# Weight hi/lo splitting in project_block moved from Vector and GpSimd to Scalar and Vector

A Trainium2 kernel in raw Bass, reviewed for correctness before it was run.

## The reference

~~~python
import math
import numpy as np
import jax
import jax.numpy as jnp
from jax import lax
D_MODEL = 1024
BATCH = 1
SEQ = 512
DEPTH = 1
CHUNK = 64
EPS = 1e-6
ADA_PARTS = 6
M_HEADS = 4
M_HEAD_DIM = 256
M_WIDTH = M_HEADS * M_HEAD_DIM
CONV_WIDTH = 4
F_BIAS_LO = 3.0
F_BIAS_HI = 6.0
D_HEADS = 4
D_QK_DIM = 128
D_V_DIM = 2 * D_QK_DIM
D_QK_WIDTH = D_HEADS * 2 * D_QK_DIM
D_V_WIDTH = D_HEADS * D_V_DIM
Q_BLOCK = 128
IN_WIDTH = 2 * M_WIDTH + M_WIDTH + M_WIDTH + 2 * M_HEADS + 2 * D_QK_WIDTH + D_V_WIDTH + 2 * D_MODEL
P_HEADS = 8
N_KEYS = 128
N_EXPERTS = N_KEYS * N_KEYS
P_TOPK = 16
P_QUERY_DIM = 256
P_HALF = P_QUERY_DIM // 2
P_TOKEN_BLOCK = 128
kernel_name = "hybrid_mlstm_diffattn_peer_block"
def rms_norm(x, gain):
    xf = x.astype(jnp.float32)
    y = xf * lax.rsqrt(jnp.mean(xf * xf, axis=-1, keepdims=True) + EPS)
    return (y * gain.astype(jnp.float32)).astype(x.dtype)
def lambda_init(layer):
    return 0.8 - 0.6 * math.exp(-0.3 * layer)
def causal_depthwise_conv(x, w, b):
    y = lax.conv_general_dilated(
        x, w[:, None, :].astype(x.dtype), window_strides=(1,),
        padding=[(CONV_WIDTH - 1, 0)], dimension_numbers=("NWC", "WIO", "NWC"),
        feature_group_count=x.shape[-1])
    return y + b.astype(x.dtype)
def mlstm_chunkwise(q, k, v, log_i, log_f):
    B, H, S, Dh = q.shape
    nc = S // CHUNK
    def to_chunks(t):
        return jnp.moveaxis(t.reshape(B, H, nc, CHUNK, *t.shape[3:]), 2, 0)
    causal = jnp.tril(jnp.ones((CHUNK, CHUNK), dtype=bool))
    def step(carry, inp):
        C, n, m = carry
        qb, kb, vb, lib, lfb = inp
        b = jnp.cumsum(lfb, axis=-1)
        a = b + m[..., None]
        d = jnp.where(causal, b[..., :, None] - b[..., None, :] + lib[..., None, :], -jnp.inf)
        m_t = jnp.maximum(a, jnp.max(d, axis=-1))
        w_inter = jnp.exp(a - m_t)
        s = jnp.einsum("bhtd,bhsd->bhts", qb, kb) * jnp.exp(d - m_t[..., None])
        num = jnp.einsum("bhts,bhsd->bhtd", s, vb) + w_inter[..., None] * jnp.einsum("bhvk,bhtk->bhtv", C, qb)
        den = jnp.sum(s, axis=-1) + w_inter * jnp.einsum("bhk,bhtk->bht", n, qb)
        h = num / jnp.maximum(jnp.abs(den), jnp.exp(-m_t))[..., None]
        m_new = m_t[..., -1]
        g_prev = jnp.exp(b[..., -1] + m - m_new)
        g_s = jnp.exp(b[..., -1:] - b + lib - m_new[..., None])
        C_new = g_prev[..., None, None] * C + jnp.einsum("bhs,bhsv,bhsk->bhvk", g_s, vb, kb)
        n_new = g_prev[..., None] * n + jnp.einsum("bhs,bhsk->bhk", g_s, kb)
        return (C_new, n_new, m_new), h
    init = (jnp.zeros((B, H, Dh, Dh), jnp.float32),
            jnp.zeros((B, H, Dh), jnp.float32),
            jnp.zeros((B, H), jnp.float32))
    xs = (to_chunks(q), to_chunks(k), to_chunks(v), to_chunks(log_i), to_chunks(log_f))
    _, hs = lax.scan(step, init, xs)
    return jnp.moveaxis(hs, 0, 2).reshape(B, H, S, Dh)
def diff_attention(q, k, v, lam):
    B, S, H, _, dqk = q.shape
    nqb = S // Q_BLOCK
    scale = dqk ** -0.5
    key_chunk = jnp.arange(S) // CHUNK
    q_blocks = jnp.moveaxis(q.reshape(B, nqb, Q_BLOCK, H, 2, dqk), 1, 0)
    def block(args):
        qb, blk = args
        q_chunk = (blk * Q_BLOCK + jnp.arange(Q_BLOCK)) // CHUNK
        mask = key_chunk[None, :] <= q_chunk[:, None]
        s = jnp.einsum("bqhcd,bkhcd->bhcqk", qb, k).astype(jnp.float32) * scale
        p = jax.nn.softmax(jnp.where(mask, s, -jnp.inf), axis=-1)
        a = p[:, :, 0] - lam * p[:, :, 1]
        return jnp.einsum("bhqk,bkhd->bqhd", a.astype(v.dtype), v)
    out = lax.map(block, (q_blocks, jnp.arange(nqb)))
    return jnp.moveaxis(out, 0, 1).reshape(B, S, H, v.shape[-1])
def hybrid_mixer(h, lam_init, w_in, b_if, conv_w, conv_b, m_head_gain, lam_q1, lam_k1, lam_q2, lam_k2,
                 d_head_gain, w_br_m, w_br_d, w_out):
    B, S, _ = h.shape
    proj = h @ w_in
    sizes = (2 * M_WIDTH, M_WIDTH, M_WIDTH, 2 * M_HEADS, D_QK_WIDTH, D_QK_WIDTH, D_V_WIDTH, D_MODEL, D_MODEL)
    m_qk, m_v, m_o, m_if, d_q, d_k, d_v, g_m, g_d = jnp.split(proj, np.cumsum(sizes)[:-1].tolist(), axis=-1)
    m_qk = jax.nn.silu(causal_depthwise_conv(m_qk, conv_w, conv_b))
    mq, mk = jnp.split(m_qk, 2, axis=-1)
    def heads(t):
        return t.reshape(B, S, M_HEADS, M_HEAD_DIM).transpose(0, 2, 1, 3).astype(jnp.float32)
    gate_pre = (m_if + b_if).astype(jnp.float32).transpose(0, 2, 1)
    log_i = gate_pre[:, :M_HEADS]
    log_f = jax.nn.log_sigmoid(gate_pre[:, M_HEADS:])
    cell = mlstm_chunkwise(heads(mq), heads(mk) * (M_HEAD_DIM ** -0.5), heads(m_v), log_i, log_f)
    cell = cell.transpose(0, 2, 1, 3).astype(h.dtype)
    y_m = rms_norm(cell, m_head_gain.reshape(M_HEADS, M_HEAD_DIM)).reshape(B, S, M_WIDTH) * jax.nn.sigmoid(m_o)
    f32 = jnp.float32
    lam = (jnp.exp(jnp.sum(lam_q1.astype(f32) * lam_k1.astype(f32)))
           - jnp.exp(jnp.sum(lam_q2.astype(f32) * lam_k2.astype(f32))) + lam_init)
    att = diff_attention(d_q.reshape(B, S, D_HEADS, 2, D_QK_DIM),
                         d_k.reshape(B, S, D_HEADS, 2, D_QK_DIM),
                         d_v.reshape(B, S, D_HEADS, D_V_DIM), lam)
    y_d = rms_norm(att, d_head_gain.reshape(D_HEADS, D_V_DIM)).reshape(B, S, D_V_WIDTH) * (1.0 - lam_init)
    merged = jax.nn.sigmoid(g_m) * (y_m @ w_br_m) + jax.nn.sigmoid(g_d) * (y_d @ w_br_d)
    return merged @ w_out
def peer_ffn(h, w_query, sub_keys, expert_u, expert_v):
    T, D = h.shape
    qry = (h @ w_query).reshape(T, P_HEADS, 2, P_HALF)
    scores = jnp.einsum("thcd,hcnd->thcn", qry, sub_keys).astype(jnp.float32)
    s_top, i_top = lax.top_k(scores, P_TOPK)
    cand_s = (s_top[:, :, 0, :, None] + s_top[:, :, 1, None, :]).reshape(T, P_HEADS, P_TOPK * P_TOPK)
    cand_i = (i_top[:, :, 0, :, None] * N_KEYS + i_top[:, :, 1, None, :]).reshape(T, P_HEADS, P_TOPK * P_TOPK)
    best_s, best_pos = lax.top_k(cand_s, P_TOPK)
    expert_idx = jnp.take_along_axis(cand_i, best_pos, axis=-1)
    gates = jax.nn.softmax(best_s, axis=-1).astype(h.dtype)
    nb = T // P_TOKEN_BLOCK
    def block(args):
        hb, eb, gb = args
        act = jax.nn.gelu(jnp.einsum("td,thkd->thk", hb, expert_u[eb]), approximate=False)
        return jnp.einsum("thk,thkd->td", act * gb, expert_v[eb])
    out = lax.map(block, (h.reshape(nb, P_TOKEN_BLOCK, D),
                          expert_idx.reshape(nb, P_TOKEN_BLOCK, P_HEADS, P_TOPK),
                          gates.reshape(nb, P_TOKEN_BLOCK, P_HEADS, P_TOPK)))
    return out.reshape(T, D)
def setup_inputs(seed: int = 0) -> dict:
    key = jax.random.key(seed)
    ks = jax.random.split(key, 26)
    f32 = jnp.float32
    def nrm(k, shape, scale):
        return jax.random.normal(k, shape, f32) * scale
    def gain(k, width):
        return 1.0 + nrm(k, (DEPTH, width), 0.05)
    f_bias = jnp.linspace(F_BIAS_LO, F_BIAS_HI, M_HEADS, dtype=f32)
    b_if = jnp.concatenate([nrm(ks[9], (DEPTH, M_HEADS), 0.1),
                            f_bias + nrm(ks[10], (DEPTH, M_HEADS), 0.1)], axis=-1)
    return {
        "x": nrm(ks[0], (BATCH, SEQ, D_MODEL), 1.0),
        "c": nrm(ks[1], (BATCH, D_MODEL), 1.0),
        "w_ada": nrm(ks[2], (DEPTH, D_MODEL, ADA_PARTS * D_MODEL), 0.5 * D_MODEL ** -0.5),
        "b_ada": nrm(ks[3], (DEPTH, ADA_PARTS * D_MODEL), 0.01),
        "g_pre_mix": gain(ks[4], D_MODEL),
        "g_post_mix": gain(ks[5], D_MODEL),
        "g_pre_ffn": gain(ks[6], D_MODEL),
        "g_post_ffn": gain(ks[7], D_MODEL),
        "w_in": nrm(ks[8], (DEPTH, D_MODEL, IN_WIDTH), D_MODEL ** -0.5),
        "b_if": b_if,
        "conv_w": nrm(ks[11], (DEPTH, CONV_WIDTH, 2 * M_WIDTH), CONV_WIDTH ** -0.5),
        "conv_b": nrm(ks[12], (DEPTH, 2 * M_WIDTH), 0.01),
        "m_head_gain": gain(ks[13], M_WIDTH),
        "lam_q1": nrm(ks[14], (DEPTH, D_QK_DIM), 0.1),
        "lam_k1": nrm(ks[15], (DEPTH, D_QK_DIM), 0.1),
        "lam_q2": nrm(ks[16], (DEPTH, D_QK_DIM), 0.1),
        "lam_k2": nrm(ks[17], (DEPTH, D_QK_DIM), 0.1),
        "d_head_gain": gain(ks[18], D_V_WIDTH),
        "w_br_m": nrm(ks[19], (DEPTH, M_WIDTH, D_MODEL), M_WIDTH ** -0.5),
        "w_br_d": nrm(ks[20], (DEPTH, D_V_WIDTH, D_MODEL), D_V_WIDTH ** -0.5),
        "w_out": nrm(ks[21], (DEPTH, D_MODEL, D_MODEL), D_MODEL ** -0.5),
        "w_query": nrm(ks[22], (DEPTH, D_MODEL, P_HEADS * P_QUERY_DIM), D_MODEL ** -0.5),
        "sub_keys": nrm(ks[23], (DEPTH, P_HEADS, 2, N_KEYS, P_HALF), P_HALF ** -0.5),
        "expert_u": nrm(ks[24], (DEPTH, N_EXPERTS, D_MODEL), D_MODEL ** -0.5),
        "expert_v": nrm(ks[25], (DEPTH, N_EXPERTS, D_MODEL), (P_HEADS * P_TOPK) ** -0.5),
    }
def reference(x, c, w_ada, b_ada, g_pre_mix, g_post_mix, g_pre_ffn, g_post_ffn, w_in, b_if, conv_w, conv_b,
              m_head_gain, lam_q1, lam_k1, lam_q2, lam_k2, d_head_gain, w_br_m, w_br_d, w_out,
              w_query, sub_keys, expert_u, expert_v):
    B, S, D = x.shape
    for l in range(DEPTH):
        ada = (jax.nn.silu(c) @ w_ada[l] + b_ada[l])[:, None, :]
        shift1, scale1, gate1, shift2, scale2, gate2 = jnp.split(ada, ADA_PARTS, axis=-1)
        h = rms_norm(x, g_pre_mix[l]) * (1.0 + scale1) + shift1
        y = hybrid_mixer(h, lambda_init(l), w_in[l], b_if[l], conv_w[l], conv_b[l], m_head_gain[l],
                         lam_q1[l], lam_k1[l], lam_q2[l], lam_k2[l], d_head_gain[l],
                         w_br_m[l], w_br_d[l], w_out[l])
        x = x + gate1 * rms_norm(y, g_post_mix[l])
        h = rms_norm(x, g_pre_ffn[l]) * (1.0 + scale2) + shift2
        y = peer_ffn(h.reshape(B * S, D), w_query[l], sub_keys[l], expert_u[l], expert_v[l]).reshape(B, S, D)
        x = x + gate2 * rms_norm(y, g_post_ffn[l])
    return x
_drawn_inputs = setup_inputs
def setup_inputs(seed=0):
    import zlib
    import numpy as np
    out = dict(_drawn_inputs(seed))
    spreads = {}
    factors = {'g_post_ffn': 4.135, 'conv_b': 7.845}
    for name, (base, spread) in spreads.items():
        noise = np.random.default_rng([zlib.crc32(name.encode()), seed]).standard_normal(out[name].shape)
        drawn = base * np.exp(spread * noise) if base else spread * noise
        out[name] = jnp.asarray(drawn.astype(out[name].dtype))
    for name, factor in factors.items():
        out[name] = (out[name] * factor).astype(out[name].dtype)
    return out
~~~

## The kernel before

This version passed the check below.

Parts that the change does not touch are left out, as marked.

~~~python
import math
from contextlib import ExitStack
import numpy as np
import concourse.bass as bass
from concourse import mybir
F32 = mybir.dt.float32
F32R = mybir.dt.float32r
U32 = mybir.dt.uint32
ALU = mybir.AluOpType
ACT = mybir.ActivationFunctionType
AX_X = mybir.AxisListType.X
P = 128
D = 1024
T = 512
KD = D // P
NT = T // P
EPS = 1e-6
HEADS = 4
DH = 256
DQK = 128
CHUNK = 64
CONV = 4
PH = 8
NK = 128
TOPK = 16
HALVES = 2
GC = 256
LAM_INIT = 0.8 - 0.6 * math.exp(-0.3 * 0)
NEG = -3.0e38
C_QK, C_MV, C_MO, C_IF = 0, 2 * D, 3 * D, 4 * D
C_DQ = C_IF + 2 * HEADS
C_DV, C_GM, C_GD = C_DQ + 2 * D, C_DQ + 3 * D, C_DQ + 4 * D
R_BADA, R_GPREMIX, R_GPOSTMIX, R_GPREFFN, R_GPOSTFFN, R_CONVB, R_C, NROWS_A = 0, 48, 56, 64, 72, 80, 96, 104
R_CONVW, R_MGAIN, R_DGAIN, NROWS_B = 0, 64, 72, 80
def wait(eng, sem, value):
    if isinstance(value, int) and value <= 0:
        return
    eng.wait_ge(sem, value)
def pairs(eng, count, peel, peel_last=False):
    first, end = int(peel), count - int(peel_last)
    if peel:
# ... lines 42 to 47 left out
    if peel_last and count > first:
        yield count - 1
def settled(eng, value):
    return value if isinstance(value, int) else eng.snap(value)
HBUF = 4
class Alloc:
# ... lines 54 to 61 left out
    def sb(self, name, shape, dt=F32):
        return self.stack.enter_context(self.nc.sbuf_tensor(f"{self.tag}_{name}", shape, dt))
    def ps(self, name, shape, dt=F32):
        return self.stack.enter_context(self.nc.psum_tensor(f"{self.tag}_{name}", shape, dt))
    def sem(self, name):
        Alloc.sems.append(self.nc.alloc_semaphore(f"{self.tag}_{name}"))
# ... lines 68 to 70 left out
def recycle_semaphores(nc, keep):
    nc.clear_and_free_semaphores([sem for sem in Alloc.sems if sem not in keep])
    nc.all_engine_barrier()
    Alloc.sems = []
def as_f32(ap):
    return ap.bitcast(F32)
def columns(w, k=KD):
# ... lines 78 to 89 left out
def head_block(nc, con, slots, A, x_src, hi, lo):
    pairs_of, by_pe = [(p, KD // 2 + p) for p in range(KD // 2)], (0, 1, 2, 3)
    order = [g for pair in pairs_of for g in pair]
    with Alloc(nc, "head") as al:
# ... lines 94 to 222 left out
        def _(act):
# ... lines 224 to 231 left out
            for p, pair in enumerate(pairs_of):
                for g in pair:
                    if g in by_pe:
                        act.wait_ge(row_done, n_pe + 1)
                        if n_pe >= 2:
                            act.wait_ge(summed_up, row_turned[n_pe - 2])
                        act.activation(row[n_pe % 2][:], ps_row[n_pe % 2][0:1, 0:GC], ACT.Copy).then_inc(row_kept, 1)
                        n_pe += 1
                act.wait_ge(scale_done, p + 1)
# ... lines 241 to 251 left out
        def _(dve):
# ... lines 253 to 260 left out
            def low(k):
                dve.wait_ge(modded, k + 1)
                dve.wait_ge(hi_done, k + 1)
                dve.tensor_tensor(lo[:, k], h[:, k % HBUF], as_f32(hi[:, k]), ALU.subtract).then_inc(lo_done, 1)
            i, turned_at = 0, []
            for p, pair in enumerate(pairs_of):
# ... lines 267 to 296 left out
            dve.scalar_tensor_tensor(out=con.lam[:], in0=esum[:, 0:1], scalar=LAM_INIT, in1=esum[:, 1:2],
                                     op0=ALU.add, op1=ALU.subtract).then_inc(lam_done, 1)
            for k in (KD - 2, KD - 1):
                low(k)
class Slots:
# ... lines 302 to 306 left out
    def rounded(self, al):
        self.whi, self.wlo = [[al.sb(f"{n}{i}", [P, KD, GC], F32R) for i in range(2)] for n in ("whi", "wlo")]
    def load_ahead(self, sp, load):
        for s in range(2):
            sp.dma_start(self.raw[s][:], load(sp, 0, s)).then_inc(self.landed[s], 16)
def project_block(nc, tag, slots, sections, make, ada=None, following=None, before=1, parts=False, begun=(), begun_k=0, closing=None,
                  between=None):
    with Alloc(nc, tag) as al:
        raw, landed, base = slots.raw, slots.landed, 16 * slots.loads
        whi, wlo = slots.whi, slots.wlo
        ahead = before + int(parts)
        home = [al.ps(f"bank{i}", [P, 512]) for i in range(4)]
        bank = list(begun) + home[len(begun):]
        part_hi, part_lo = al.sem("part_hi"), al.sem("part_lo")
        w_hi, w_lo, units = al.sem("w_hi"), al.sem("w_lo"), al.sem("units")
        freed = [al.sem(f"freed{i}") for i in range(4)]
        al.freed, al.banks = freed, bank
        empty_vector, empty_scalar = make(al)
        if ada:
            con, A, ada0, from_group, to_group = ada
            w_ada = A["w_ada"]
            ada_w, acc = al.sb("ada_w", [P, KD, GC]), [al.sb(f"ada_acc{i}", [P, GC]) for i in range(2)]
            ps_ada = al.ps("ps_ada", [P, 512])
            ada_in, acc_step, summed_up, ada_done = map(al.sem, ("ada_in", "acc_step", "summed_up", "ada_done"))
        plan, g0, u0 = [], 0, 0
        for kind, groups, load, operand in sections:
            per = {"T": 2, "N": 4}[kind]
            plan.append((kind, groups, load, operand, g0, u0, per))
            g0, u0 = g0 + groups, u0 + groups * per
        slots.loads += g0 // 2
        pieces = [slice(k, k + 2) for k in range(0, KD, 2)] if parts else []
        block = al.block()
        @block.sync
        def _(sp):
            if between:
                between[2](sp)
            for kind, groups, load, operand, gb, ub, per in plan:
                for it in range(groups // 2):
                    for s in range(2):
                        if not (isinstance(it, int) and gb + it == 0):
                            src = load(sp, it, s)
                            wait(sp, w_lo, gb + 2 * it + s - 1 - before)
                            sp.dma_start(raw[s][:], src).then_inc(landed[s], 16)
                        n = gb + 2 * it + s - 1 - (from_group if ada else 0)
                        if ada and 0 <= n < to_group - from_group:
                            wait(sp, acc_step, KD * n)
                            col = ada0 * P + n * GC
                            sp.dma_start(ada_w[:], w_ada[col // GC].rearrange("p (k n) -> p k n", k=KD)).then_inc(ada_in, 16)
            if following:
                sp.wait_ge(w_lo, g0 - 1 - before)
                sp.dma_start(raw[0][:], following(sp, 0, 0)).then_inc(landed[0], 16)
            if ada and g0 == to_group:
                n = to_group - from_group - 1
                sp.wait_ge(acc_step, KD * n)
                col = ada0 * P + n * GC
                sp.dma_start(ada_w[:], w_ada[col // GC].rearrange("p (k n) -> p k n", k=KD)).then_inc(ada_in, 16)
            if following:
                sp.wait_ge(w_lo, g0 - before)
                sp.dma_start(raw[1][:], following(sp, 0, 1)).then_inc(landed[1], 16)
        @block.gpsimd
        def _(pool):
            if between:
                between[3](pool)
            for kind, groups, load, operand, gb, ub, per in plan:
                for it in pairs(pool, groups // 2, gb == 0):
                    for s in range(2):
                        if isinstance(it, int) and gb + 2 * it + s < ahead:
                            continue
                        pool.wait_ge(w_hi, gb + 2 * it + s + 1 - before)
                        pool.tensor_tensor(wlo[s][:], raw[s][:], as_f32(whi[s][:]), ALU.subtract).then_inc(w_lo, 1)
            if following:
                pool.wait_ge(w_hi, g0 + 1 - before)
                pool.tensor_tensor(wlo[0][:], raw[0][:], as_f32(whi[0][:]), ALU.subtract).then_inc(w_lo, 1)
        @block.tensor
        def _(pe):
            for sec, (kind, groups, load, operand, gb, ub, per) in enumerate(plan):
                if between and between[0] == sec:
                    between[1](pe)
                for it in pairs(pe, groups // 2, gb == 0):
                    for s in range(2):
                        group = gb + 2 * it + s if isinstance(it, int) else KD
                        if group >= ahead:
                            pe.wait_ge(w_lo, gb + 2 * it + s + 1 - before)
                        xh, xl = operand(s)
                        for c in range(per):
                            b = (s * per + c) % 4
                            use = (ub + s * per + c) // 4 + it * (2 * per // 4)
                            wait(pe, freed[b], use)
                            ks = range(KD)
                            if group == 0 and c < len(begun):
                                ks = range(begun_k, KD)
                            for k in ks:
                                if parts and group == before and c == 0 and k % 2 == 0:
                                    if k < KD - 2:
                                        pe.wait_ge(part_lo, k // 2 + 1)
                                    else:
                                        pe.wait_ge(w_lo, 1)
                                if kind != "N":
                                    cs = slice(c * P, (c + 1) * P)
                                    ops = ((whi[s][:, k, cs], xh[:, k, :]), (whi[s][:, k, cs], xl[:, k, :]),
                                           (wlo[s][:, k, cs], xh[:, k, :]))
                                    out = bank[b][:]
                                else:
                                    ts = slice(c * P, (c + 1) * P)
                                    ops = ((xh[:, k, ts], whi[s][:, k, :]), (xh[:, k, ts], wlo[s][:, k, :]),
                                           (xl[:, k, ts], whi[s][:, k, :]))
                                    out = bank[b][:, 0:GC]
                                for n, (a, m) in enumerate(ops):
                                    mm = pe.matmul(out, a, m, start=(k == 0 and n == 0), stop=(k == KD - 1 and n == 2))
                            mm.then_inc(units, 1)
                        if ada and from_group <= gb < to_group:
                            n = gb - from_group + 2 * it + s
                            pe.wait_ge(acc_step, KD * (n + 1))
                            for m in range(2):
                                mm = pe.matmul(ps_ada[:, bass.ds(2 * n + m, 1)],
                                               acc[s][:, m * P:(m + 1) * P], con.ones[:, 0:1], start=True, stop=True)
                            mm.then_inc(summed_up, 1)
            if closing:
                pe.wait_ge(w_lo, g0 + 1 - before)
                for b in range(2):
                    pe.wait_ge(freed[b], u0 // 4)
                closing(pe, bank[0:2])
        def view(eng):
            for sec, (kind, groups, load, operand, gb, ub, per) in enumerate(plan):
                for it in pairs(eng, groups // 2, True, sec == len(plan) - 1):
                    for s in range(2):
                        first = ub + (2 * it + s) * per
                        last_group = isinstance(it, int) and gb + 2 * it + s + 1 == g0
                        ready = isinstance(it, int) and gb + 2 * it + s + 1 < ahead
                        if eng is nc.vector and not ready and (following or not last_group):
                            o = 1 - s
                            eng.wait_ge(landed[o], base + 16 * (gb // 2 + it + s + 1))
                            wait(eng, units, first)
                            eng.tensor_copy(whi[o][:], raw[o][:]).then_inc(w_hi, 1)
                        if ada and from_group <= gb < to_group and eng is nc.vector:
                            n = gb - from_group + 2 * it + s
                            eng.wait_ge(ada_in, 16 * (n + 1))
                            wait(eng, summed_up, n - 1)
                            ada_columns(eng, ada_w, con.silu_c, acc[s][:], acc_step, KD * n)
                        for c in range(per):
                            b = (s * per + c) % 4
                            yield sec, it, s, c, first + c, bank[b], freed[b]
        @block.vector
        def _(dve):
            if parts:
                dve.wait_ge(landed[before], base + 16)
            for n, part in enumerate(pieces):
                hi_sem, lo_sem = (part_hi, part_lo) if n < len(pieces) - 1 else (w_hi, w_lo)
                hi, lo, src = whi[before][:, part], wlo[before][:, part], raw[before][:, part]
                dve.tensor_copy(hi, src).then_inc(hi_sem, 1)
                dve.wait_ge(hi_sem, n + 1 if hi_sem is part_hi else 1)
                dve.tensor_tensor(lo, src, as_f32(hi), ALU.subtract).then_inc(lo_sem, 1)
            empty_vector(dve, view(dve), units)
            if ada:
                n = 2 * (to_group - from_group)
                dve.wait_ge(summed_up, to_group - from_group)
                dve.tensor_tensor(con.ada[:, ada0:ada0 + n], ps_ada[:, 0:n], con.cols_a[:, ada0:ada0 + n],
                                  ALU.add).then_inc(ada_done, 1)
                if ada0 + n == 6 * KD:
                    dve.wait_ge(ada_done, 1)
                    dve.scalar_tensor_tensor(out=con.scale_b[:], in0=con.ada[:, 32:40], scalar=1.0,
                                             in1=con.cols_a[:, R_GPREFFN:R_GPREFFN + 8], op0=ALU.add, op1=ALU.mult)
                    for dst, gain, gate in ((con.gate_a, R_GPOSTMIX, 16), (con.gate_b, R_GPOSTFFN, 40)):
                        dve.tensor_tensor(dst[:], con.ada[:, gate:gate + 8], con.cols_a[:, gain:gain + 8], ALU.mult)
        @block.scalar
        def _(act):
            empty_scalar(act, view(act), units)
    return bank[0:2]
def w_group(w, col0, step=GC):
    v = columns(w)
    def load(sp, it, s):
        return v[:, :, bass.ds(settled(sp, col0 + it * 2 * GC + s * step), GC)]
    return load
class Aside:
    GROUPS, UNITS = 4, 8
    def __init__(self, al, slots, load, hT, dst, bank):
        self.slots, self.load, self.hT, self.dst, self.bank = slots, load, hT, dst, bank
        self.base = 16 * slots.loads
        slots.loads += self.GROUPS // 2
        self.whi, self.wlo = slots.whi, slots.wlo
        self.hi_done, self.lo_done, self.unit_done, self.unit_kept = map(
            al.sem, ("aside_hi_done", "aside_lo_done", "unit_done", "unit_kept"))
    def loads(self, sp, following):
        for g in range(2, self.GROUPS + 2):
            wait(sp, self.lo_done, 2 * (g - 2))
            src = self.load(sp, g // 2, g % 2) if g < self.GROUPS else following(sp, 0, g % 2)
            sp.dma_start(self.slots.raw[g % 2][:], src).then_inc(self.slots.landed[g % 2], 16)
    def split_hi(self, act, g, part):
        ks = slice(part * KD // 2, (part + 1) * KD // 2)
        if part == 0:
            act.wait_ge(self.slots.landed[g % 2], self.base + 16 * (g // 2 + 1))
            wait(act, self.unit_done, 2 * (g - 1))
        act.activation(self.whi[g % 2][:, ks], self.slots.raw[g % 2][:, ks], ACT.Copy).then_inc(self.hi_done, 1)
    def split_lo(self, dve, g, part):
        ks = slice(part * KD // 2, (part + 1) * KD // 2)
        dve.wait_ge(self.hi_done, 2 * (g - 1) + part + 1)
        dve.tensor_tensor(self.wlo[g % 2][:, ks], self.slots.raw[g % 2][:, ks], as_f32(self.whi[g % 2][:, ks]),
                          ALU.subtract).then_inc(self.lo_done, 1)
    def products(self, pe, u, quarter):
        g, s, cs = u // 2, u // 2 % 2, slice(u % 2 * P, (u % 2 + 1) * P)
# ... lines 507 to 510 left out
        for k in range(quarter * KD // 4, (quarter + 1) * KD // 4):
            for i, (a, m) in enumerate(((self.whi, self.hT[0]), (self.whi, self.hT[1]), (self.wlo, self.hT[0]))):
                mm = pe.matmul(self.bank[:], a[s][:, k, cs], m[:, k, :], start=(k == 0 and i == 0),
                               stop=(k == KD - 1 and i == 2))
        if quarter == 3:
            mm.then_inc(self.unit_done, 1)
    def keep(self, act, u):
        act.wait_ge(self.unit_done, u + 1)
        act.activation(self.dst[:, u], self.bank[:], ACT.Copy).then_inc(self.unit_kept, 1)
def mlstm_inputs_block(nc, con, slots, A, hT, qk, v, out_gate, gates):
    w = A["w_in"][0]
    ROWS_OF = ((0, 0), (32, HEADS))
# ... lines 523 to 538 left out
    def make(al):
# ... lines 540 to 544 left out
        for n in ("zeroed", "landed", "cut", "done"):
            g[n] = al.sem(f"gate_{n}")
        def vector(dve, units_of, units):
            dve.wait_ge(g["landed"], 32)
            dve.tensor_copy(g["hi"][:], g["raw"][:]).then_inc(g["cut"], 1)
            dve.wait_ge(g["cut"], 1)
            dve.tensor_tensor(g["lo"][:], g["raw"][:], as_f32(g["hi"][:]), ALU.subtract).then_inc(g["cut"], 1)
            for sec, it, s, c, u, bank, freed in units_of:
                if sec == 2:
# ... lines 554 to 591 left out
def mlstm_block(nc, con, slots, load, hT, sg, following, qk, v, out_gate, pre, y_hi, y_lo):
    H = HEADS
    steps = [(h, i) for h in range(H) for i in range(NT)]
    N, LATE = len(steps), 5
    HI_AT = {0: (2, 0), 1: (2, 1), 5: (3, 0), 6: (3, 1), 11: (4, 0), 13: (4, 1)}
    LO_AT = {1: (2, 0), 2: (2, 1), 6: (3, 0), 7: (3, 1), 12: (4, 0), 14: (4, 1)}
    FILL = [0, 1, 2, 4, 5, 6, 8, 9, 10, 12, 16, 17]
    HALF_AT = {n: (2 + i // 2, i % 2) for i, n in enumerate(FILL)}
    KEEP_AT = {n: u for n, (u, half) in HALF_AT.items() if half == 1}
# ... lines 601 to 603 left out
    with Alloc(nc, "mlstm") as al:
# ... lines 605 to 632 left out
        def _(act):
# ... lines 634 to 641 left out
            for h in range(H):
                act.wait_ge(gb_done, h + 1)
                act.activation(gb[:, h], ps_n[h][:], ACT.Copy).then_inc(gb_kept, 1)
            aside.keep(act, 1)
            act.wait_ge(col_done, 1)
            act.activation(floor[:], ps_t[:, NT * H:2 * NT * H].rearrange("p (t h) -> p t h", h=H),
                           ACT.Exp).then_inc(floor_done, 1)
            for n in range(N + LATE):
# ... lines 650 to 659 left out
                for c in range(2):
                    for h in behind(n, 4 + c):
                        act.wait_ge(tmp_done, 2 * h + c + 1)
                        act.activation(y_hi[:, 2 * h + c], tmp[:, c], ACT.Copy).then_inc(hi_done, 1)
                if n in KEEP_AT:
                    aside.keep(act, KEEP_AT[n])
# ... lines 666 to 731 left out
        def _(dve):
            dve.wait_ge(act_pre, 3)
            dve.scalar_tensor_tensor(out=lf, in0=gates[:, 1], scalar=0.0, in1=logf, op0=ALU.min,
                                     op1=ALU.subtract).then_inc(dve_pre, 1)
            dve.wait_ge(ones_done, 1)
            dve.wait_ge(dve_pre, 1)
            dve.tensor_tensor_scan(fsum[:], ones4, lf, 0.0, ALU.mult, ALU.add).then_inc(dve_pre, 1)
            dve.wait_ge(dve_pre, 2)
            dve.tensor_tensor(a[:], gates[:, 0], fsum[:], ALU.subtract).then_inc(dve_pre, 1)
            dve.wait_ge(dve_pre, 3)
            dve.tensor_tensor_scan(g[:], a[:], a[:], 0.0, ALU.max, ALU.max).then_inc(dve_pre, 1)
            dve.wait_ge(dve_pre, 4)
            dve.scalar_tensor_tensor(out=nm[:], in0=fsum[:], scalar=-1.0, in1=g[:], op0=ALU.mult,
                                     op1=ALU.subtract).then_inc(dve_pre, 1)
            for part in range(2):
                aside.split_lo(dve, 1, part)
# ... lines 748 to 782 left out
            for n in range(N + LATE):
# ... lines 784 to 804 left out
                for h in behind(n, LATE):
                    for c in range(2):
                        dve.wait_ge(hi_done, 2 * h + c + 1)
                        dve.tensor_tensor(y_lo[:, 2 * h + c], tmp[:, c], as_f32(y_hi[:, 2 * h + c]),
                                          ALU.subtract).then_inc(lo_done, 1)
                for h in behind(n, 0):
                    cells(h)
def gated_branch_block(nc, tag, slots, load, y, sg, merged, following, m_hl=None, ada=None):
    def make(al):
        prod = [al.sb(f"prod{i}", [P, T]) for i in range(2)]
        added, m_hi_done, m_lo_done, sig_done = map(al.sem, ("added", "m_hi_done", "m_lo_done", "sig_done"))
        def vector(dve, units_of, units):
            for sec, it, s, c, u, bank, freed in units_of:
                ch = 4 * it + 2 * s + c
# ... lines 819 to 822 left out
                else:
# ... lines 824 to 830 left out
                    dve.tensor_tensor(m_hl[1][:, ch], prod[c][:], as_f32(m_hl[0][:, ch]),
                                      ALU.subtract).then_inc(m_lo_done, 1)
        def scalar(act, units_of, units):
            for ch in range(KD):
# ... lines 835 to 839 left out
def attention_inputs_block(nc, con, slots, A, hT, qk, v):
    w = A["w_in"][0]
    def make(al):
        def vector(dve, units_of, units):
            for sec, it, s, c, u, bank, freed in units_of:
                if sec == 1:
# ... lines 846 to 848 left out
        def scalar(act, units_of, units):
            for sec, it, s, c, u, bank, freed in units_of:
                if sec == 0:
                    act.wait_ge(units, u + 1)
                    act.activation(qk[:, bass.ds(4 * it + 2 * s + c, 1), :],
                                   bank[:].rearrange("p (a t) -> p a t", a=1), ACT.Copy).then_inc(freed, 1)
        return vector, scalar
    op = lambda s: hT
    project_block(nc, "proj_d", slots, [("T", 8, w_group(w, C_DQ), op), ("N", 4, w_group(w, C_DV), op)], make,
                  (con, A, 32, 0, 8), w_group(w, C_GD))
def attention_block(nc, con, slots, load, hT, sg, following, qk, v, y_hi, y_lo):
    scale = DQK ** -0.5
    steps = [(h, j) for h in range(HEADS) for j in range(NT)]
    N = len(steps)
    HI_AT = {4 * g - 4 + part: (g, part) for g in range(1, 5) for part in range(2)}
    LO_AT = {4 * g - 3 + part: (g, part) for g in range(1, 5) for part in range(2)}
    COUNTS = [2] * 13 + [1] * 6
    QUARTERS = [range(sum(COUNTS[:n]), sum(COUNTS[:n + 1])) for n in range(N + 3)]
    KEEP_AT = {n: q // 4 for n in range(N + 3) for q in QUARTERS[n] if q % 4 == 3}
    def ended(n):
        return [(steps[n - 1 - c][0], c) for c in range(2) if 0 <= n - 1 - c < N and steps[n - 1 - c][1] == NT - 1]
    with Alloc(nc, "attn") as al:
# ... lines 871 to 931 left out
        def _(act):
            def norm(n):
                w = (steps[n][1] + 1) * P
                act.wait_ge(at_done, n + 1)
                wait(act, o_done, n)
                act.activation(awt[:, 0:w], ps_t[:, 0:w], ACT.Copy).then_inc(awt_done, 1)
                if n + 1 in KEEP_AT:
                    aside.keep(act, KEEP_AT[n + 1])
# ... lines 940 to 943 left out
            for n in range(N + 3):
# ... lines 945 to 958 left out
                for h, c in ended(n - 1):
                    act.wait_ge(tr_done, 2 * h + c + 1)
                    gain = con.cols_b[:, R_DGAIN + 2 * h + c:R_DGAIN + 2 * h + c + 1]
                    act.activation(y_hi[:, 2 * h + c], ps_y[:], ACT.Copy, scale=gain).then_inc(hi_done, 1)
        @block.gpsimd
        def _(pool):
# ... lines 965 to 969 left out
        def _(dve):
# ... lines 971 to 981 left out
            def weights(n):
# ... lines 983 to 991 left out
                dve.scalar_tensor_tensor(out=aw[:, 0:w], in0=p[n % 2][0][:, 0:w], scalar=rs[n % 2][:, 0:1],
                                         in1=p1w[:, 0:w], op0=ALU.mult, op1=ALU.subtract).then_inc(a_done, 1)
            def mean(n):
                dve.wait_ge(ss_done, n + 1)
# ... lines 996 to 1004 left out
            for n in range(N + 3):
# ... lines 1006 to 1015 left out
                for h, c in ended(n - 1):
                    dve.wait_ge(hi_done, 2 * h + c + 1)
                    gain = con.cols_b[:, R_DGAIN + 2 * h + c:R_DGAIN + 2 * h + c + 1]
                    dve.scalar_tensor_tensor(out=y_lo[:, 2 * h + c], in0=ps_y[:], scalar=gain,
                                             in1=as_f32(y_hi[:, 2 * h + c]), op0=ALU.mult,
                                             op1=ALU.subtract).then_inc(lo_done, 1)
def finish_block(nc, con, slots, A, m_hl, y, x, late_w, x_src, x1, hi, lo):
    units_of = [(t, g) for g in range(4) for t in (0, 1)] + [(t, g) for t in (2, 3) for g in range(4)]
    LAST = [max(i for i, u in enumerate(units_of) if u[0] == t) for t in range(NT)]
    NORMS = [(0, 0), (0, 1), (1, 0), (1, 1), (0, 2), (1, 2), (0, 3), (1, 3)]
    U = len(units_of)
# ... lines 1027 to 1029 left out
    with Alloc(nc, "fin") as al:
# ... lines 1031 to 1051 left out
        def _(sp):
            sp.dma_start(raw[0][:], load_out(sp, 1, 0)).then_inc(landed[0], 16)
            sp.wait_ge(w_lo, 1)
            sp.dma_start(raw[1][:], load_out(sp, 1, 1)).then_inc(landed[1], 16)
            for t in range(NT):
                sp.dma_start(x[:, t], x_src[tokens(t), :]).then_inc(x_in[t], 16)
            for s in range(2):
                sp.wait_ge(w_lo, 2 + s)
                sp.dma_start(raw[s][:], load_query(sp, 0, s)).then_inc(landed[s], 16)
            for t in range(NT):
# ... lines 1062 to 1071 left out
        def _(pe):
            def unit(i):
                t, g = units_of[i]
                b = i % 4
                wait(pe, w_lo, g)
                wait(pe, freed[b], i // 4)
                for k in range(KD):
# ... lines 1079 to 1122 left out
            turn(2)
            pe.wait_ge(w_lo, 4)
            pe.wait_ge(low_done, 4)
            for b in range(2):
# ... lines 1127 to 1130 left out
        def _(act):
            def split_hi(n):
                act.wait_ge(landed[n % 2], base + 16 * (n // 2 + 1))
                dst = w_hi_of[n] if n < 4 else slots.whi[0]
                if n == 4:
                    act.wait_ge(units, units_of.index((3, 0)) + 1)
                act.activation(dst[:], raw[n % 2][:], ACT.Copy).then_inc(w_hi, 1)
            def keep_row(n):
                act.wait_ge(spread, n + 1)
                row = row_a if n < 2 else con.row_b
                act.activation(row[:, n % 2 * 512:(n % 2 + 1) * 512], ps_row[:], ACT.Copy).then_inc(row_done, 1)
            def square_unit(i):
                t, g = units_of[i]
# ... lines 1144 to 1160 left out
            for i in range(U):
# ... lines 1162 to 1177 left out
                if i >= U - 2:
                    half = i - U + 2
                    act.wait_ge(back, half + 1)
                    act.activation(con.h0[:, half * 512:(half + 1) * 512], ps_x[:], ACT.Copy).then_inc(h0_kept, 1)
            modulate(2)
            square_tile(3)
            modulate(3)
        @block.vector
        def _(dve):
# ... lines 1187 to 1192 left out
            def split_lo(n):
                dve.wait_ge(w_hi, n)
                dst, src = (w_lo_of[n], w_hi_of[n]) if n < 4 else (slots.wlo[0], slots.whi[0])
                dve.tensor_tensor(dst[:], raw[n % 2][:], as_f32(src[:]), ALU.subtract).then_inc(w_lo, 1)
            def empty(i):
                t, g = units_of[i]
                dve.wait_ge(sq_done, i + 1)
                dve.wait_ge(row_done, g // 2 + 1)
                dve.tensor_tensor(y[:, t, cols(g)], bank[i % 4][:, 0:GC], row_a[:, cols(g)],
                                  ALU.mult).then_inc(freed[i % 4], 1)
            def mean(kind, t):
                if kind == 0:
                    dve.wait_ge(sq_done, LAST[t] + 1)
# ... lines 1206 to 1224 left out
            def rounded(t):
                for half in range(2):
# ... lines 1227 to 1230 left out
                    dve.tensor_tensor(lo[:, ks, tokens(t)], h[t % 2][:, ks, :], as_f32(hi[:, ks, tokens(t)]),
                                      ALU.subtract).then_inc(low_done, 1)
            diagonals(0)
            split_lo(1)
# ... lines 1235 to 1311 left out
U_RING, R_STEPS, G_STEPS, G_TOK = 4, 12, 16, 8
TD = T - P
ND = TD // P
SLOTS = PH * TOPK
ROWS = 4
NEXP = NK
# ... lines 1318 to 1362 left out
HC = PH * HALVES
PIECES, LATE_HEADS = 4, 2
def query_block(nc, con, slots, ring, A, hT, qry, keys, rt, uhi, ulo, cut_hi, cut_lo, begun):
    with Alloc(nc, "query") as al:
# ... lines 1367 to 1379 left out
        def _(sp):
# ... lines 1381 to 1383 left out
            for g in range(2, PH):
                wait(sp, w_lo, g - 2)
                sp.dma_start(raw[g % 2][:], load(sp, g // 2, g % 2)).then_inc(landed[g % 2], 16)
            for m in range(U_RING):
                sp.wait_ge(w_lo, PH - 2 + m // 2)
                ring.load_u(sp, A, m, m)
        @block.gpsimd
        def _(pool):
            for g in range(1, PH):
                pool.wait_ge(w_hi, g)
                pool.tensor_tensor(wlo[g % 2][:], raw[g % 2][:], as_f32(whi[g % 2][:]), ALU.subtract).then_inc(w_lo, 1)
        @block.tensor
        def _(pe):
            def group(g):
                s = g % 2
                if g > 0:
                    pe.wait_ge(w_lo, g)
                some = slice(2 * P, T) if g == 0 else slice(0, T)
                for c in range(2):
# ... lines 1403 to 1434 left out
        def _(act):
            def keep_scores(h):
                for q in range(2):
                    act.wait_ge(scored, 2 * h + q + 1)
                    wait(act, rt.searched, h - 1)
                    act.activation(rt.sc[h % 2][:, 4 * q:4 * q + 4, :], ps[2 * (h % 2) + q][:],
                                   ACT.Copy).then_inc(rt.kept, 1)
            for g in range(PH):
                if g + 1 < PH:
                    act.wait_ge(landed[(g + 1) % 2], base + 16 * ((g + 1) // 2 + 1))
                    wait(act, units, 2 * g)
                    act.activation(whi[(g + 1) % 2][:], raw[(g + 1) % 2][:], ACT.Copy).then_inc(w_hi, 1)
                for c in range(2):
                    b = (2 * g + c) % 4
                    act.wait_ge(units, 2 * g + c + 1)
                    act.activation(qry[:, 2 * g + c, :], bank[b][:], ACT.Copy).then_inc(freed[b], 1)
                if g > 0:
                    keep_scores(g - 1)
                if g == PH - 2:
                    act.wait_ge(ring.u_in[0], 16)
                    act.activation(uhi[0][:], ring.tile[0].rearrange("p (k n) -> p k n", k=KD), ACT.Copy).then_inc(cut_hi, 1)
            keep_scores(PH - 1)
        @block.vector
        def _(dve):
# ... lines 1459 to 1465 left out
            dve.tensor_tensor(ulo[0][:], ring.tile[0].rearrange("p (k n) -> p k n", k=KD), as_f32(uhi[0][:]),
                              ALU.subtract).then_inc(cut_lo, 1)
class Gathered:
    def __init__(self, al):
# ... lines 1470 to 1501 left out
PAIR_BLOCKS = (0, 0, 1, 16), (16, 1, 4, 8), (40, 4, 8, 4), (56, 8, 16, 1)
PAIRS = 64
N_SEARCH = LATE_HEADS * PIECES
N_ROUTE = N_SEARCH + NT * R_STEPS
N_MID, N_HOT = 4, TD // G_TOK
N_HOT0 = N_ROUTE + N_MID
N_TAIL = NEXP - N_HOT0 - N_HOT
LAST_FLUSH = [N_HOT0 + N_HOT + 3 * i + 1 for i in range(4)]
FIRST_LOADS = N_HOT0 + N_HOT + 14
# ... lines 1511 to 1525 left out
IN_AT, OUT_AT = slots_of_steps()
RING = U_RING
G_RUN = 4 * 8 * G_TOK
def experts_block(nc, con, ring, hot, hot_all, stage, early, got, rt, A, hT, acts, gmat, x1, dst, vhi, vlo, cut_hi, cut_lo):
    u = A["expert_u"]
    with Alloc(nc, "xin") as al:
# ... lines 1532 to 1578 left out
        END = NEXP - 7
        block = al.block()
        assert N_TAIL > 0 and N_TAIL % 4 == 0
        STAGES, RANKS = 10, 9
# ... lines 1583 to 1711 left out
        def _(act):
            def cut(n):
                act.wait_ge(landed[n % U_RING], 16 * (n // U_RING + 1))
                wait(act, u_done, n - 1)
                act.activation(uhi[n % 2][:], cut_of[n % U_RING], ACT.Copy).then_inc(hi_done, 1)
            def rounded(n):
                s = n % RING
                act.wait_ge(v_in[s], 16 * (n // RING + 1))
                wait(act, used, n - RING + 1)
                act.activation(vhi[s][:], v[s], ACT.Copy).then_inc(vhi_done, 1)
                act.wait_ge(wt_done, n + 1)
                act.activation(whi[s][:], wt[n % 2][:], ACT.Copy).then_inc(whi_done, 1)
            def every(n):
                if n < NEXP - 1:
# ... lines 1726 to 1736 left out
            def gates(gi, q):
                m = G_STEPS * gi + q
                for b in range(2):
# ... lines 1740 to 1743 left out
                    act.activation(stage[q // 8][:, :, t0:t0 + 4], ps_g[b].rearrange("p t i -> p i t"),
                                   ACT.Copy).then_inc(staged, 1)
            for n in range(NEXP):
                every(n)
# ... lines 1748 to 1788 left out
        def _(dve):
            def cut(n):
                dve.wait_ge(hi_done, n + 1)
                dve.tensor_tensor(ulo[n % 2][:], cut_of[n % U_RING], as_f32(uhi[n % 2][:]), ALU.subtract).then_inc(lo_done, 1)
            def at(tt, k):
                dve.wait_ge(chosen, STAGES * tt + k)
# ... lines 1795 to 1811 left out
            def route(tt, s):
# ... lines 1813 to 1831 left out
                elif s == 3:
                    top8(lambda x: best[:, x, hi8], c2_of, tt, 6, PH)
                    wait(dve, exp_done, tt)
                    dve.tensor_tensor(eg, best, best[:, :, 0:1].to_broadcast([P, PH, TOPK]),
                                      ALU.subtract).then_inc(sub_done, 1)
                elif s == 4:
                    where(lambda x: bpos[:, x, hi8], lambda x: best[:, x, hi8], c2_of, tt, 7, PH)
# ... lines 1839 to 1872 left out
            def pair_ranks(tt):
# ... lines 1874 to 1899 left out
                done(9)
                dve.tensor_tensor(rank[1], bpos, rank[1], ALU.subtract).then_inc(chosen, 1)
            def copy_slots(tt):
                dve.wait_ge(slots_t, tt)
# ... lines 1904 to 1915 left out
            def weighted(n):
# ... lines 1917 to 1923 left out
                dve.wait_ge(vhi_done, n + 1)
                dve.tensor_tensor(vlo[s][:], v[s], as_f32(vhi[s][:]), ALU.subtract).then_inc(vlo_done, 1)
                dve.wait_ge(whi_done, n + 1)
                dve.tensor_tensor(wlo[s][:], wt[n % 2][:], as_f32(whi[s][:]), ALU.subtract).then_inc(wlo_done, 1)
            for n in range(NEXP):
                if n == NEXP - 1:
# ... lines 1930 to 2009 left out
def build_program(nc, A, out):
    Alloc.sems = []
    x1 = nc.dram_tensor("x1_scratch", (T, D), F32, kind="Internal").ap()
    acts = nc.dram_tensor("act_scratch", (NK * NK, TD), F32, kind="Internal").ap()
    gmat = nc.dram_tensor("gate_scratch", (NK // 4, TD // (8 * G_TOK), NK, G_RUN), F32, kind="Internal").ap()
# ... lines 2015 to 2024 left out
NAMES = ["x", "c", "w_ada", "b_ada", "g_pre_mix", "g_post_mix", "g_pre_ffn", "g_post_ffn", "w_in", "b_if", "conv_w",
         "conv_b", "m_head_gain", "lam_q1", "lam_k1", "lam_q2", "lam_k2", "d_head_gain", "w_br_m", "w_br_d", "w_out",
         "w_query", "sub_keys", "expert_u", "expert_v"]
def kernel(**inputs):
# ... lines 2029 to 2032 left out
    for name in NAMES:
# ... lines 2034 to 2040 left out
        views[name] = nc.dram_tensor(f"in_{name}", a.shape, mybir.dt.from_np(a.dtype), kind="ExternalInput").ap()
    rows = np.concatenate([np.asarray(inputs[name])[0] for name in ("expert_u", "expert_v")], axis=1)
    arrays["in_expert_rows"] = rows
    views["expert_rows"] = nc.dram_tensor("in_expert_rows", rows.shape, mybir.dt.from_np(rows.dtype),
                                          kind="ExternalInput").ap()
    out = nc.dram_tensor("out", inputs["x"].shape, F32, kind="ExternalOutput").ap()
# ... lines 2047 to 2050 left out
~~~

## The change

The change takes the streamed weight split in `project_block` off GpSimd, which is slow at two-input elementwise work and shares its SBUF port with Vector. Scalar now rounds each raw group into `whi` with an `ACT.Copy` activation at the start of the preceding group. Vector subtracts to make `wlo` between the first and second unit of that group. Both halves are issued from the shared `view` generator, so the loads, the matmuls and the semaphore counts keep their form.

~~~diff
--- before.py
+++ after.py
@@ -366,18 +366,8 @@
         @block.gpsimd
         def _(pool):
             if between:
                 between[3](pool)
-            for kind, groups, load, operand, gb, ub, per in plan:
-                for it in pairs(pool, groups // 2, gb == 0):
-                    for s in range(2):
-                        if isinstance(it, int) and gb + 2 * it + s < ahead:
-                            continue
-                        pool.wait_ge(w_hi, gb + 2 * it + s + 1 - before)
-                        pool.tensor_tensor(wlo[s][:], raw[s][:], as_f32(whi[s][:]), ALU.subtract).then_inc(w_lo, 1)
-            if following:
-                pool.wait_ge(w_hi, g0 + 1 - before)
-                pool.tensor_tensor(wlo[0][:], raw[0][:], as_f32(whi[0][:]), ALU.subtract).then_inc(w_lo, 1)
         @block.tensor
         def _(pe):
             for sec, (kind, groups, load, operand, gb, ub, per) in enumerate(plan):
                 if between and between[0] == sec:
@@ -432,19 +422,24 @@
                     for s in range(2):
                         first = ub + (2 * it + s) * per
                         last_group = isinstance(it, int) and gb + 2 * it + s + 1 == g0
                         ready = isinstance(it, int) and gb + 2 * it + s + 1 < ahead
-                        if eng is nc.vector and not ready and (following or not last_group):
+                        splits = not ready and (following or not last_group)
+                        if eng is nc.scalar and splits:
                             o = 1 - s
                             eng.wait_ge(landed[o], base + 16 * (gb // 2 + it + s + 1))
                             wait(eng, units, first)
-                            eng.tensor_copy(whi[o][:], raw[o][:]).then_inc(w_hi, 1)
+                            eng.activation(whi[o][:], raw[o][:], ACT.Copy).then_inc(w_hi, 1)
                         if ada and from_group <= gb < to_group and eng is nc.vector:
                             n = gb - from_group + 2 * it + s
                             eng.wait_ge(ada_in, 16 * (n + 1))
                             wait(eng, summed_up, n - 1)
                             ada_columns(eng, ada_w, con.silu_c, acc[s][:], acc_step, KD * n)
                         for c in range(per):
+                            if eng is nc.vector and splits and c == 1:
+                                o = 1 - s
+                                eng.wait_ge(w_hi, gb + 2 * it + s + 2 - before)
+                                eng.tensor_tensor(wlo[o][:], raw[o][:], as_f32(whi[o][:]), ALU.subtract).then_inc(w_lo, 1)
                             b = (s * per + c) % 4
                             yield sec, it, s, c, first + c, bank[b], freed[b]
         @block.vector
         def _(dve):
~~~

## The check

The check is the build for the chip, then a run in the instruction-level simulator with its race detector on. The run must end, and the outputs must be finite and agree with the reference within bounds. The ways it can end:

A. it passes
B. a data race: two accesses to the same memory (SBUF, PSUM or DRAM) that nothing orders, a PSUM bank conflict among them
C. a semaphore race: a wait that different increments can meet, or an increment or clear that is not ordered with a wait and can change what the wait sees
D. deadlock or hang: instructions wait on each other for ever, whether the build finds the cycle, the simulator stops, or the run times out
E. NaN or inf turns up in an output or on the way
F. wrong values: finite, but they differ from the reference by more than the check allows
G. a read of memory that was never written or still holds another tile's data, or an access out of bounds
H. the build refuses the kernel: no space, an operand or instruction that the hardware rules do not allow, or a check of the builder such as low-precision accumulation
I. the chip stops the program with an error

## The review, before the run

**Who now issues the split.** Both halves live inside the generator `view(eng)`. Its instructions exist only if the block's callback iterates the generator. Vector's callbacks shown all do so (`for sec, it, s, c, u, bank, freed in units_of`). Scalar must now do so as well, because the hi split sits under `if eng is nc.scalar and splits:`. The three callers of `project_block` compare as follows.

- `attention_inputs_block`: `scalar` iterates `units_of` over both sections. The split is emitted.
- `mlstm_inputs_block`: the scalar callback is not shown. It very likely iterates, since the convolved q/k need an activation.
- `gated_branch_block`: the callback is `def scalar(act, units_of, units): for ch in range(KD):`. It walks channels, not `units_of`. Before the change, `view(act)` emitted nothing of its own, so ignoring it was harmless. The diff does not touch this function. Unless the hidden body calls `next(units_of)`, the generator body never runs.

**Counting the gated block.** Channel index `4 * it + 2 * s + c` over KD = 8 means four "T" groups of two units. `before=1` and `parts` is presumably False, so `ahead = 1`.
- At `it=0, s=0`, `ready` is `1 < 1`, which is False. `following` is passed, so `splits` is True.
- Vector yields unit 0 and empties it. At `c == 1` it issues `eng.wait_ge(w_hi, gb + 2 * it + s + 2 - before)`, which is `w_hi >= 1`.
- The only remaining incrementer of `w_hi` outside `parts` is Scalar's activation, which was never emitted. `w_hi` stays 0 and Vector stops.
- TensorE finishes group 0, then waits `w_lo >= 1` for group 1. SP loads group 2 and then waits `w_lo >= 1` for group 3. GpSimd no longer has a fallback loop. Nothing can advance.

**Counts where Scalar does iterate.** With `before=1`, groups 1 to g0 are split (g0 being the following block's group 0). That gives g0 increments each of `w_hi` and `w_lo`. This meets `closing`'s `g0 + 1 - before` and SP's final `g0 - before`. Safe.

**Reuse of `whi[o]` and `wlo[o]`.** Scalar waits `units >= first`, so TensorE has finished the group that last read slot `o`. Vector's write to `wlo[o]` follows through `w_hi`. Safe.

**Reuse of `raw`.** SP reloads after `w_lo`. Vector's subtraction is the last reader, and it is ordered after Scalar's read. Safe.

**Circular waits in the iterating blocks.** Scalar's split at group n needs `landed[o]` and the units of groups before n. Vector has emptied its share of those before it waits at `c == 1`. No cycle found.

**Two incrementers of `w_hi`.** With `parts`, Vector's last piece increments `w_hi` and then waits for 1, while Scalar now increments the same semaphore for later groups. At its first split, `landed[o]` and `units >= first` do not order Scalar after that wait. At the default `before=1`, if Scalar's work on units 0 and 1 waits on Vector's results, the order exists, because the pieces precede `empty_vector`. If not, the wait can be met by the wrong increment. This is the second suspicion and cannot be closed from the visible lines.

**Operands and numerics.** `ACT.Copy` into an F32R tile is already used by `Aside.split_hi` and `query_block`. The subtraction takes its low part from the stored `whi`, so any rounding difference is compensated. All operands are in SBUF at partition 0. No new space is needed.

**GpSimd body.** It is empty when `between` is None, which should be harmless.

**Least trust.** `gated_branch_block`'s scalar callback against the new `eng is nc.scalar` branch in `view`.

Chances: A 6%, B 3%, C 11%, D 75%, E 1%, F 1%, G 1%, H 2%, I 0%.

Forecast: D

## The result

The version failed with a semaphore race.

~~~text
SemaphoreRace: DVE (I-1142) waits for semaphore $142 proj_m_w_hi >= 1, which can be met by Activation (I-1596) (incremented it to 1) and also by DVE (I-1140) (incremented it to 2): on hardware the wait may pass after either.
~~~

## The repair

A later version passed the same check. Against the failing version:

~~~diff
--- before.py
+++ after.py
@@ -431,31 +431,31 @@
                             eng.activation(whi[o][:], raw[o][:], ACT.Copy).then_inc(w_hi, 1)
                         if ada and from_group <= gb < to_group and eng is nc.vector:
                             n = gb - from_group + 2 * it + s
                             eng.wait_ge(ada_in, 16 * (n + 1))
                             wait(eng, summed_up, n - 1)
                             ada_columns(eng, ada_w, con.silu_c, acc[s][:], acc_step, KD * n)
                         for c in range(per):
                             if eng is nc.vector and splits and c == 1:
                                 o = 1 - s
-                                eng.wait_ge(w_hi, gb + 2 * it + s + 2 - before)
+                                eng.wait_ge(w_hi, gb + 2 * it + s + 2 - ahead)
                                 eng.tensor_tensor(wlo[o][:], raw[o][:], as_f32(whi[o][:]), ALU.subtract).then_inc(w_lo, 1)
                             b = (s * per + c) % 4
                             yield sec, it, s, c, first + c, bank[b], freed[b]
         @block.vector
         def _(dve):
             if parts:
                 dve.wait_ge(landed[before], base + 16)
             for n, part in enumerate(pieces):
-                hi_sem, lo_sem = (part_hi, part_lo) if n < len(pieces) - 1 else (w_hi, w_lo)
+                lo_sem = part_lo if n < len(pieces) - 1 else w_lo
                 hi, lo, src = whi[before][:, part], wlo[before][:, part], raw[before][:, part]
-                dve.tensor_copy(hi, src).then_inc(hi_sem, 1)
-                dve.wait_ge(hi_sem, n + 1 if hi_sem is part_hi else 1)
+                dve.tensor_copy(hi, src).then_inc(part_hi, 1)
+                dve.wait_ge(part_hi, n + 1)
                 dve.tensor_tensor(lo, src, as_f32(hi), ALU.subtract).then_inc(lo_sem, 1)
             empty_vector(dve, view(dve), units)
             if ada:
                 n = 2 * (to_group - from_group)
                 dve.wait_ge(summed_up, to_group - from_group)
                 dve.tensor_tensor(con.ada[:, ada0:ada0 + n], ps_ada[:, 0:n], con.cols_a[:, ada0:ada0 + n],
                                   ALU.add).then_inc(ada_done, 1)
                 if ada0 + n == 6 * KD:
                     dve.wait_ge(ada_done, 1)
~~~

## Which parts matter

Each of these was run through the same check:

- only the part of the repair at lines 440 to 440 (from `eng.wait_ge(w_hi, gb + 2 * it + s + 2 - before)`) of the failing version: failed with a semaphore race, as before
- only the part of the repair at lines 449 to 452 (from `hi_sem, lo_sem = (part_hi, part_lo) if n < len(pieces) - 1 else (w_hi,`) of the failing version: deadlocked ("DeadlockException: Deadlock detected! / simulate(): machine quiescent with 46 timeline(s) still parked — deadlock: /   core 0 I-1156: parked on SemWait { wait: SyncWait { sync_type: semaphore, id: 142, ant_name: Some("proj_m_w_hi"), wait_mode: sem_ge_imm, wait_value: Some(2), wait_reg: None }, receive_overhead_ns: 7 }")

## Why

**The fault.** After the change, `w_hi` has two incrementers in the block tagged `proj_m`: Vector and Scalar. The message itself shows that this block runs with `parts`. Without `parts`, `pieces` is empty and Vector never increments `w_hi`.

With KD = 8 there are four pieces, and the last one takes `(w_hi, w_lo)`. Vector runs `dve.tensor_copy(hi, src).then_inc(hi_sem, 1)`, then waits for `w_hi >= 1`, then subtracts. That wait is meant for Vector's own copy.

The other incrementer is `eng.activation(whi[o][:], raw[o][:], ACT.Copy).then_inc(w_hi, 1)` on Scalar. It waits only for `landed[o]` and `units`. Neither orders it after Vector's wait:
- `landed` comes from a DMA, and the load that the first split needs takes no wait on `w_lo` in SP's code.
- The call that sets `before` is left out. With the default `before=1`, the first split is in the trip with `s` = 1 and needs `units >= per` (2 if the first section, left out here, is of kind "T"). Those are group 0's units. In TensorE's code group 0 passes neither `group >= ahead` nor `group == before`, so it takes no wait on the pieces.
- With `before=0`, `first` is 0 and `wait` emits nothing.

**The message.** In the simulated run Activation raised the count to 1, and Vector's copy then raised it to 2. A wait for 1 can be met by either, so it does not prove that Vector's copy is done. In the earlier version Vector made both kinds of increment, and it passed its own wait before entering the generator. The value 1 could then mean only the last piece.

**The repair.** It has two halves, and the runs show that both are needed.

The lines from 449 send all four pieces to `part_hi` and wait `n + 1` there. `part_hi` is then Vector's alone and `w_hi` is Scalar's alone. This removes the ambiguity, so it is a cure and not a silencing. `lo_sem` behaves as before.

The line at 440 corrects the count. `ahead` is `before + int(parts)`, so `- ahead` takes off the one increment that the pieces no longer give. At the first split, `gb + 2 * it + s + 2` is 3 for `before=1` and 2 for `before=0`. The wait becomes 1 in both cases, where it had been 2. Without `parts` the value does not change.

**The runs of parts.** Line 440 alone still fails with a semaphore race, because `w_hi` still has two incrementers.

Lines 449 to 452 alone deadlock at `proj_m_w_hi` >= 2. In code order, Scalar gives its first increment before its units of the first splitting trip. Vector waits for 2 between the first and second unit of that same trip. Scalar's second increment lies in its next trip, after its work on the current units.

**Not settled.** The printed lines do not show what keeps Scalar from reaching that second increment, since its callback in this block is left out. Scalar waiting there for Vector's second unit would fit, though at `before=1` the same wait on group 0's units would have put Scalar's first increment after the pieces, against the message. The value of `before` in `proj_m` is not shown either.

## On a chip

It could do harm on a chip: if Scalar's increment meets the wait first, Vector may subtract a last piece of `whi[before]` that its own copy has not finished writing, so `wlo[before]` comes out wrong with no error. This rests on the code and on the Trainium skill, "VectorE: DVE Perf Modes", which reports stale same-engine reads when no semaphore separates two Vector instructions. No run above shows the wrong values themselves.

## The review in hindsight

The review named the true cause under "Two incrementers of `w_hi`" and even wrote that "the wait can be met by the wrong increment", but gave C only 11% and chose D.

The step that went wrong is "The only remaining incrementer of `w_hi` outside `parts` is Scalar's activation, which was never emitted." It rested on the scalar callback in `gated_branch_block`, whose loop body is left out. The review stated its own exception, a hidden `next(units_of)`, and then weighed it as unlikely. The repaired version passes with that function untouched, so the callback must drive the generator.

The semaphore suspicion stood mostly on visible lines, though the call that turns `parts` on is left out. For order, a chain must lead from Vector's increment for the last piece, or from its wait on it, to Scalar's activation. The activation's only visible waits are `landed[o]` and `wait(eng, units, first)`. The `pe` loop, at the default `before=1`, gives group 0 no wait on `part_lo` or `w_lo`. The review left room for order through Scalar's hidden unit work. With no visible edge and a second engine newly added to a shared count, that suspicion deserved more weight than one resting on an unseen loop body.

## What to carry to other kernels

When work moves to another engine, list every incrementer of each semaphore it signals, prologue code included. A count that was sound because one engine made all the increments in program order can become ambiguous once a second engine shares it, unless some other wait orders the increments. Where a wait is meant for one producer's increment, give each producer its own semaphore or let some other wait order the increments. Recount every wait that included the increments moved away, and check that an instruction which needs both producers' data is still ordered after both: here the split alone deadlocked and the recount alone still raced.
